# A change to a kernel

A Trainium2 kernel in raw Bass. Each change is traced through the code before it is run; then its result is given, and at the end why.

## The inputs

From the reference program:

~~~python
D_MODEL = 1024
BATCH = 1
SEQ = 512
DEPTH = 1
DEC_BATCH = 1
DEC_SEQ = 64
PAST_LEN = 1024
CHUNK = 64
D_MIX = D_MODEL
D_POOL = D_MIX // 2
POOL_WINDOWS = (2, 4, 8, 16)
N_POOL_GROUPS = len(POOL_WINDOWS)
POOL_GROUP_W = D_POOL // N_POOL_GROUPS
POOL_HIST = max(POOL_WINDOWS) - 1
D_FOX = D_MIX - D_POOL
FOX_HEADS = 8
FOX_HEAD_DIM = D_FOX // FOX_HEADS
Q_BLOCK = 128
N_MEM = 256
MEM_HEADS = 4
MEM_HEAD_DIM = D_MODEL // MEM_HEADS
D_FF = ((8 * D_MODEL // 3 + 127) // 128) * 128
CONV_W = 3
D_IN = D_POOL + 3 * D_FOX + FOX_HEADS
FORGET_BIAS = 3.0
EPS = 1e-6
kernel_name = 'hybrid_pool_fox_stream_encoder_step'
_drawn_inputs = setup_inputs
def setup_inputs(seed: int = 0) -> dict:
    key = jax.random.key(seed)
    ks = jax.random.split(key, 32)
    f32 = jnp.float32
    nrm = lambda k, shape, s: jax.random.normal(k, shape, f32) * s
    inp = {
        'x_prompt': nrm(ks[0], (BATCH, SEQ, D_MODEL), 1.0),
        'x_sample': nrm(ks[1], (DEC_BATCH, DEC_SEQ, D_MODEL), 1.0),
        'cache_fox_k': nrm(ks[2], (DEPTH, DEC_BATCH, PAST_LEN, FOX_HEADS, FOX_HEAD_DIM), 1.0),
        'cache_fox_v': nrm(ks[3], (DEPTH, DEC_BATCH, PAST_LEN, FOX_HEADS, FOX_HEAD_DIM), 1.0),
        'cache_fox_logf': jax.nn.log_sigmoid(FORGET_BIAS + nrm(ks[4], (DEPTH, DEC_BATCH, PAST_LEN, FOX_HEADS), 1.0)),
        'state_pool': nrm(ks[5], (DEPTH, DEC_BATCH, POOL_HIST, D_POOL), 1.0),
        'state_ffn_conv': nrm(ks[6], (DEPTH, DEC_BATCH, CONV_W - 1, D_FF), 1.0),
        'cache_mem_k': nrm(ks[7], (DEPTH, DEC_BATCH, N_MEM, MEM_HEADS, MEM_HEAD_DIM), 1.0),
        'cache_mem_v': nrm(ks[8], (DEPTH, DEC_BATCH, N_MEM, MEM_HEADS, MEM_HEAD_DIM), 1.0),
        'mem_prompt': nrm(ks[9], (BATCH, N_MEM, D_MODEL), 1.0),
        'g_mix': 1.0 + nrm(ks[10], (DEPTH, D_MODEL), 0.05),
        'w_in': nrm(ks[11], (DEPTH, D_MODEL, D_IN), D_MODEL ** -0.5),
        'b_f': FORGET_BIAS + nrm(ks[12], (DEPTH, FOX_HEADS), 0.5),
        'w_pool': nrm(ks[13], (DEPTH, N_POOL_GROUPS, POOL_GROUP_W, POOL_GROUP_W), POOL_GROUP_W ** -0.5),
        'pool_scale': 1.0 + nrm(ks[14], (DEPTH, D_POOL), 0.1),
        'w_o': nrm(ks[15], (DEPTH, D_MIX, D_MODEL), D_MIX ** -0.5),
        'g_xq': 1.0 + nrm(ks[16], (DEPTH, D_MODEL), 0.05),
        'g_mkv': 1.0 + nrm(ks[17], (DEPTH, D_MODEL), 0.05),
        'w_mq': nrm(ks[18], (DEPTH, D_MODEL, D_MODEL), D_MODEL ** -0.5),
        'w_mk': nrm(ks[19], (DEPTH, D_MODEL, D_MODEL), D_MODEL ** -0.5),
        'w_mv': nrm(ks[20], (DEPTH, D_MODEL, D_MODEL), D_MODEL ** -0.5),
        'w_mo': nrm(ks[21], (DEPTH, D_MODEL, D_MODEL), D_MODEL ** -0.5),
        'g_ffn': 1.0 + nrm(ks[22], (DEPTH, D_MODEL), 0.05),
        'w_up': nrm(ks[23], (DEPTH, D_MODEL, 2 * D_FF), D_MODEL ** -0.5),
        'conv_w': nrm(ks[24], (DEPTH, CONV_W, D_FF), CONV_W ** -0.5),
        'conv_b': nrm(ks[25], (DEPTH, D_FF), 0.01),
        'w_down': nrm(ks[26], (DEPTH, D_FF, D_MODEL), D_FF ** -0.5),
        'g_final': 1.0 + nrm(ks[27], (D_MODEL,), 0.05),
    }
    return inp
def setup_inputs(seed=0):
    import zlib
    import numpy as np
    out = dict(_drawn_inputs(seed))
    spreads = {}
    factors = {'cache_fox_logf': 3.535, 'g_xq': 8.0, 'conv_b': 8.0}
    for name, (base, spread) in spreads.items():
        noise = np.random.default_rng([zlib.crc32(name.encode()), seed]).standard_normal(out[name].shape)
        drawn = base * np.exp(spread * noise) if base else spread * noise
        out[name] = __import__('jax').numpy.asarray(drawn.astype(out[name].dtype))
    for name, factor in factors.items():
        out[name] = (out[name] * factor).astype(out[name].dtype)
    return out
~~~

## The kernel

This version passes the check below. Parts that the changes do not touch are left out, as marked.

~~~python
from contextlib import ExitStack
import concourse.bass as bass
from concourse import mybir
from concourse.alu_op_type import AluOpType as ALU
ACT = mybir.ActivationFunctionType
F32 = mybir.dt.float32
F32R = mybir.dt.float32r
X = mybir.AxisListType.X
P = 128
EPS = 1e-6
MASKED = -1e30
DMA_SCRATCH = 3072
class Tally:
    def __init__(self, sem):
        self.sem, self.now = sem, 0
# ... lines 16 to 18 left out
def build(nc, a, o):
    TP, D = a["x_prompt"].shape[1:]
    TS = a["x_sample"].shape[1]
    T = TP + TS
    H = T // 2
    KT = D // P
    PAST, HEADS, DH = a["cache_fox_k"].shape[2:]
    DFOX = HEADS * DH
    PAIRS = HEADS // 2
    NHIST, DPOOL = a["state_pool"].shape[2:]
    GROUPS = DPOOL // P
# ... lines 30 to 33 left out
    NT = TP // P
    CT = PAST // P
    KEYS = PAST + TS
    QSCALE = float(DH) ** -0.5
# ... lines 38 to 41 left out
    assert sum(c[1] for c in CHUNKS) == NF
    W_V, W_QK, W_U, W_O, W_MK, W_MV, W_MQ, W_MO = 0, 4, 12, 16, 24, 32, 40, 48
    A_QK, A_U, A_O, A_MQ, A_MO = 0, 8, 16, 24, 32
    W_UP, W_DOWN, A_UP, A_DOWN = [], [], [], []
    w_all, a_all = 56, 40
    for _, nf in CHUNKS:
        W_UP.append(w_all)
        W_DOWN.append(w_all + 2 * nf)
        A_UP.append(a_all)
        A_DOWN.append(a_all + 2 * nf)
        w_all += 2 * nf + KT
        a_all += 2 * nf + KT
# ... lines 54 to 69 stand in the diff
    decay_s_dram = nc.dram_tensor("decay_sample", (HEADS, KEYS), F32, kind="Internal").ap()
    ctx = ExitStack()
    with ctx:
        slab_bytes = (nc.sbuf_bytes_remaining - 96) // 32 * 32
        slab_at = (nc.sbuf_base + 31) // 32 * 32
        ctx.enter_context(nc.sbuf_tensor("slab", [P, slab_bytes // 4], F32))
        at = {}
        here = [0]
        def place(name, shape, dtype=F32):
            size = 4
            for s in shape[1:]:
                size *= s
            at[name] = here[0]
            here[0] += (size + 31) // 32 * 32
            assert here[0] <= slab_bytes, (name, here[0], slab_bytes)
            return nc.alloc_sbuf_tensor_at(name, shape, dtype, offset=slab_at + at[name])
        w_raw = [place(f"w_raw{s}", [P, D]) for s in range(2)]
        w_hi = [place(f"w_hi{s}", [P, D], F32R) for s in range(2)]
        w_lo = [place(f"w_lo{s}", [P, D], F32R) for s in range(2)]
        flat_a = [place(f"a_{s}", [P, KT * T + P - TS], F32R) for s in ("hi", "lo")]
        a_hi, a_lo = (x[:, 0:KT * T].rearrange("p (k t) -> p k t", k=KT) for x in flat_a)
# ... lines 91 to 93 left out
        causal = place("causal", [P, P])
# ... lines 95 to 111 left out
        phase = here[0]
        here[0] = at["b_lo"]
        decay_s = place("decay_s", [P, KEYS])
# ... lines 115 to 121 stand in the diff
        assert here[0] <= at["b_hi"] + 4 * GROUPS * T
        here[0] = phase
        v_both = place("v_both", [P, NT, HEADS, 2, DH], F32R)
        own_both = place("own_both", [TS, HEADS, 2, DH], F32R)
        q_hi = place("q_hi", [P, 2, 2 * T], F32R)
        q_lo = place("q_lo", [P, 2, 2 * T], F32R)
        Q_AT = (0, T + TS)
# ... lines 129 to 151 stand in the diff
        log_s = place("log_s", [HEADS, KEYS])
        ones_row = place("ones_row", [HEADS, KEYS])
# ... lines 154 to 156 left out
        wf_hi = place("wf_hi", [P, KT, P], F32R)
        wf_both = place("wf_both", [P, KT, P], F32R)
# ... lines 159 to 164 stand in the diff
        here[0] = at["b_lo"]
        xs_both = place("xs_both", [P, KT, P], F32R)
        vs_sum = place("vs_sum", [TS, DFOX])
        normed = place("normed", [P, 2, T])
        assert here[0] <= at["ident"]
        here[0] = phase
# ... lines 171 to 174 left out
        here[0] = mem_at
        diff_hi = place("diff_hi", [P, 2, T], F32R)
        diff_lo = place("diff_lo", [P, 2, T], F32R)
        here[0] = at["mem_lo"] + 4 * KT * MEM
        gate_tok = place("gate_tok", [P, NT + 1, HEADS])
        assert here[0] <= at["k_new"]
        here[0] = at["decay_p"]
# ... lines 182 to 185 left out
        here[0] = max(here[0], at["prob_p"])
# ... lines 187 to 189 left out
        here[0] = at["decay_p"]
        mem_squares = place("mem_squares", [P, MT, D])
        assert here[0] <= at["pool_tok"]
        here[0] = at["pt"]
# ... lines 194 to 198 left out
        here[0] = slab_bytes - 3 * 4 * T - 96
# ... lines 200 to 203 left out
        here[0] = at["gained"]
        spt = place("spt", [P, MT, MH, 2, TS], F32R)
        assert here[0] <= at["square_sum"]
        here[0] = at["square_sum"]
        mo_sample = place("mo_sample", [P, KT, TS])
        here[0] = at["a_hi"]
        mem_tok = place("mem_tok", [P, MT, D])
        here[0] = at["b_hi"]
        early_raw = [place(f"early_raw{s}", [P, D]) for s in range(2)]
        assert here[0] <= at["b_hi"] + 4 * (KT // 2) * T
        here[0] = at["b_lo"] + 4 * (KT // 2) * T
        ck_tok = place("ck_tok", [P, MT, D])
        assert here[0] <= at["ident"]
        here[0] = at["b_hi"] + 4 * (KT // 2) * T
        cv_tok = place("cv_tok", [P, MT, D])
        assert here[0] <= at["b_lo"]
        here[0] = mem_at
# ... lines 221 to 223 left out
        here[0] = mem_at + 2 * 4 * KT * MEM
# ... lines 225 to 230 left out
        here[0] = mem_at
# ... lines 232 to 244 left out
        ps = [ctx.enter_context(nc.psum_tensor(f"ps{n}", [P, 2, 512], F32)) for n in range(4)]
        ACC, SC, OB = ps[0:2], ps[2], ps[3]
        TB = [ps[1][:, 0], ps[1][:, 1]]
        def sem(name):
            return ctx.enter_context(nc.semaphore(name))
# ... lines 250 to 255 stand in the diff
        early_ready = sem("early_ready")
        consts_ready, masks_ready, masks_split = sem("consts_ready"), sem("masks_ready"), sem("masks_split")
# ... lines 258 to 275 left out
        decay_landed = [sem("decay_landed0"), sem("decay_landed1")]
        decay_s_landed = sem("decay_s_landed")
        decay_ready, decay_s_ready = [sem("decay_ready0"), sem("decay_ready1")], sem("decay_s_ready")
# ... lines 279 to 282 left out
        scores_done, scores_taken = sem("scores_done"), sem("scores_taken")
# ... lines 284 to 325 left out
        def project(slot, x_hi, x_lo, acc, feature_tiles, total, ready=None, late=1, first=0, last=None):
            last = total - 1 if last is None else last
            for k in feature_tiles:
                if ready is not None and k == total - late:
                    nc.tensor.wait_ge(*ready)
                c = slice(k * P, k * P + P)
                for w, x in ((w_hi, x_hi), (w_hi, x_lo), (w_lo, x_hi)):
                    for h in range(2):
                        mm = nc.tensor.matmul(acc[:, h, 0:H], w[slot][:, c], x[:, k, h * H:h * H + H],
                                              start=(k == first and w is w_hi and x is x_hi),
                                              stop=(k == last and w is w_lo))
            if feature_tiles[-1] == last:
                mm.then_inc(weight_used, 1)
# ... lines 339 to 344 left out
        def round_weights(eng, n, slot, late=False):
            fewer = 16 * MEMORY_EARLY if late or (isinstance(n, int) and n >= W_MQ) else 0
            eng.wait_ge(weight_landed[slot], (n // 2) * 16 + 16 - fewer if isinstance(n, int) else n * 8 + (16 - 8 * slot - fewer))
            if not isinstance(n, int) or n >= 2:
                eng.wait_ge(weight_used, n - 1)
            nc.scalar.activation(w_hi[slot][:], w_raw[slot][:], ACT.Copy).then_inc(weight_hi_ready, 1)
        def rest_of_weights(eng, n, slot):
            eng.wait_ge(weight_hi_ready, n + 1)
            nc.vector.tensor_tensor(w_lo[slot][:], w_raw[slot][:], w_hi[slot][:].bitcast(F32),
                                    ALU.subtract).then_inc(weight_lo_ready, 1)
        def minus(out, x, hi):
            return nc.vector.tensor_tensor(out, x, hi, ALU.subtract)
        def scaled_minus(out, x, scale, hi):
            return nc.vector.scalar_tensor_tensor(out, x, scale, hi, ALU.mult, ALU.subtract)
        def f32(x):
            return x.bitcast(F32)
# ... lines 361 to 375 left out
        def last_prob_turn(t):
            for b in range(t - 2, -1, -2):
                if TURNS[b][0] == "P":
                    return TURNS[b][1]
            return None
        def turns_of(s):
            j, e = divmod(s, ENTRIES)
# ... lines 383 to 396 stand in the diff
            return x[..., 1, :]
        def by_head(x):
            return x.rearrange("p (h d) -> p h d", d=DH)
        def output_of(g):
            j, e = divmod(g, ENTRIES)
            n = OUTPUTS * j + min(e // 2, OUTPUTS - 1)
# ... lines 403 to 409 stand in the diff
                return W_QK + 2 * (j + 2)
            return W_QK + 2 * (j + 1) + 1 if e == 1 and j >= 1 else None
# ... lines 412 to 414 left out
        U_ORDER = [3, 2, 1, 0]
# ... lines 416 to 418 left out
        def turn_shape(e):
            if e < 2 * NT:
# ... lines 421 to 433 stand in the diff
            return x.rearrange("p (g x q) -> p g x q", x=2, q=q)
        def window(engine, g, after, sums):
            src, end = u_all[:, g, :], U_S + TS
# ... lines 437 to 482 left out
        def _(sp):
            sp.dma_start(rows_in[0:KT, 0, :], a["g_mix"][0].rearrange("(k p) -> k p", p=P)).then_inc(g_mix_landed, 16)
            v_cols = slice(DPOOL + 2 * DFOX, DPOOL + 3 * DFOX)
            for t in range(NT + 1):
                x = a["x_prompt"][0, t * P:t * P + P, :] if t < NT else a["x_sample"][0]
                sp.dma_start(x_tok[0:x.shape[0], t, :], x).then_inc(x_landed[t], 16)
                if t == NT - 1:
                    sp.dma_start(w_raw[0][:, 0:DFOX], w_in[0:P, v_cols]).then_inc(weight_first_landed, 16)
            sp.dma_start(w_raw[0][:, DFOX:2 * DFOX], w_in[P:2 * P, v_cols]).then_inc(weight_landed[0], 16)
# ... lines 492 to 526 left out
            for i in range(2 * KT):
# ... lines 528 to 532 left out
                raw, landed, _ = memory_raw(i)
# ... lines 534 to 547 left out
        def _(pool):
            link = Tally(pool_link)
            def after(ins):
                link.inc(ins)
                pool.wait_ge(pool_link, link.now)
# ... lines 553 to 582 left out
            nc.gpsimd.memset(u_all[:, :, 0:NHIST], 0.0).then_inc(masks_ready, 1)
            pool.wait_ge(v_copied, NT + 1)
            pool.dma_start(o["fox_v_prompt"][0, 0].rearrange("(t p) h d -> p t (h d)", p=P), v_out[:, 0:NT, :]).then_inc(stored, 16)
            pool.dma_start(o["fox_v_sample"][0, 0].rearrange("t h d -> t (h d)"), v_out[0:TS, NT, :]).then_inc(stored, 16)
            pool.wait_ge(cum_ready, 2)
            pool.dma_start(decay_p_dram, cum_p[:]).then_inc(cum_stored, 16)
            pool.dma_start(decay_s_dram, cum_s[:]).then_inc(cum_stored, 16)
            pool.wait_ge(cum_stored, 32)
# ... lines 591 to 614 stand in the diff
                                        f32(hi_slots(vc_both[:])), ALU.subtract).then_inc(vc_ready, 1)
            def output_low(j):
                pool.wait_ge(o_hi_ready, j + 1)
                nc.gpsimd.tensor_tensor(b_lo[:, GROUPS + j, :], o_sum[j % 2][:], f32(b_hi[:, GROUPS + j, :]),
                                        ALU.subtract).then_inc(o_low_ready, 1)
            def mask_sample(j):
                pool.wait_ge(decay_s_landed, 32 * (j + 1))
                pool.wait_ge(masks_split, 2)
                nc.gpsimd.tensor_tensor(decay_s[:, PAST:KEYS], decay_s[:, PAST:KEYS], causal_s[:],
                                        ALU.add).then_inc(decay_s_ready, 1)
            def load_sample(j):
                if j >= 1:
                    pool.wait_ge(scores_taken, ENTRIES * j)
                for h in range(2):
                    row = decay_s_dram[2 * j + h:2 * j + h + 1, :]
                    pool.dma_start(decay_s[h * DH:h * DH + DH, :], row.partition_broadcast(DH)).then_inc(decay_s_landed, 16)
            def load_cache_k(j):
                heads = slice(2 * j, 2 * j + 2)
                if j >= 1:
                    pool.wait_ge(turn_done, TURN[("K", j - 1, 1)] + 1)
                pool.dma_start(kc_raw[:], a["cache_fox_k"][0, 0, :, heads, :].rearrange("(c p) h d -> p c (h d)", p=P)).then_inc(cache_k_landed, 16)
            def load_cache_v(j):
                heads = slice(2 * j, 2 * j + 2)
                if j >= 1:
                    pool.wait_ge(vc_ready, j)
                pool.dma_start(vc_raw[:], a["cache_fox_v"][0, 0, :, heads, :].rearrange("(c p) h d -> p c (h d)", p=P)).then_inc(cache_v_landed, 16)
# ... lines 641 to 643 left out
            load_cache_v(0)
            pool.wait_ge(v_free, NT + 1)
            load_sample(0)
# ... lines 647 to 665 stand in the diff
            pool.wait_ge(turn_done, TURN[("P", N_ENTRIES - 4)] + 1)
            pool.wait_ge(acc_free, A_U + 2)
            window(nc.gpsimd, U_ORDER[1], after, sums_of(1)).then_inc(window_ready, 1)
            pool.wait_ge(pv_done, N_ENTRIES)
            pool.dma_start(wp_raw[:], a["w_pool"][0].rearrange("g c d -> c g d")).then_inc(wp_landed, 16)
            pool.wait_ge(weight_used, W_O)
# ... lines 672 to 680 left out
            pool.wait_ge(weight_used, W_O + KT)
# ... lines 682 to 685 left out
            for t in range(MT):
                pool.wait_ge(kv_hi, MT + 1 + t)
                nc.gpsimd.tensor_tensor(mv_lo[:, 1, t, :], cv_tok[:, t, :], f32(mv_hi[:, 1, t, :]),
                                        ALU.subtract).then_inc(values_lo_by_gpsimd, 1)
            pool.wait_ge(kv_out, 4)
            pool.dma_start(o["mem_v_prompt"][0, 0].rearrange("(t p) h d -> p t (h d)", p=P), kv_tok[:]).then_inc(stored, 16)
            pool.wait_ge(acc_free, A_UP[0])
            pool.dma_start(g_final[:], a["g_final"].rearrange("(x d) -> x d", x=1).partition_broadcast(P)).then_inc(g_final_landed, 16)
# ... lines 694 to 697 left out
        def _(act):
            link = Tally(act_link)
            def after(ins):
                link.inc(ins)
                act.wait_ge(act_link, link.now)
            def copy(out, x, scale=1.0):
                return nc.scalar.activation(out, x, ACT.Copy, scale=scale)
# ... lines 705 to 713 left out
            def turned_hi(k):
                act.wait_ge(h_turned, k + 1)
                copy(a_hi[:, k, 0:TP], turn_bank(k), g_mix[:, k:k + 1]).then_inc(h_hi_ready, 1)
# ... lines 717 to 719 left out
            def normed_high(k):
                act.wait_ge(weight_used, k // 2 + 1)
# ... lines 722 to 770 left out
            for t in range(NT):
                bank, scale = ACC[t // 2][:, t % 2], stat[:, 48 + t:49 + t]
                copy(hi_slots(v_both[:, t]), by_head(bank), scale)
                copy(v_out[:, t, :], bank, scale).then_inc(v_copied, 1)
# ... lines 775 to 783 left out
            copy(v_out[0:TS, NT, :], vs_sum[:], scale).then_inc(v_copied, 1)
            def finish_q(j):
                n, b, acc = W_QK + 2 * j, j % 2, ACC[0]
                act.wait_ge(weight_used, n + 1)
                if j >= 2:
                    act.wait_ge(scores_done, ENTRIES * (j - 1))
                copy(by_half(q_hi[0:DH, b, 0:T]), halves(acc[0:DH]), QSCALE)
                for d, x in second_head(q_hi[DH:P, b], acc[DH:P]):
                    ins = copy(d, x, QSCALE)
                ins.then_inc(qk_hi_ready, 1)
            def finish_k(j):
                n, b, acc = W_QK + 2 * j + 1, j % 2, ACC[j == 0]
# ... lines 796 to 801 stand in the diff
            round_weights(act, 7, 1)
            def exponentials(s):
                j, e = divmod(s, ENTRIES)
                if e < 2 * NT:
                    act.wait_ge(scores_taken, s + 1)
# ... lines 807 to 809 left out
                elif e == ENTRIES - 1:
                    act.wait_ge(sample_min, j + 1)
                    nc.scalar.activation(prob_s[:], prob_s[:], ACT.Exp, bias=fox_stat[:, s, 3:4],
# ... lines 813 to 821 stand in the diff
                        act.wait_ge(pv_done, ENTRIES * j)
                    copy(hi_slots(vc_both[:]), vc_raw[:].rearrange("p c (h d) -> p (c h) d", h=2)).then_inc(vc_hi_ready, 1)
                if s < N_ENTRIES and e < ENTRIES - 1:
                    exponentials(s)
                for t in turns_of(s):
                    what = TURNS[t]
                    act.wait_ge(turn_done, t + 1)
                    if what[0] == "K":
                        if what[1] >= 1:
                            act.wait_ge(scores_done, ENTRIES * what[1])
# ... lines 832 to 842 left out
                if out is not None:
# ... lines 844 to 848 left out
                    copy(o_aux[DH:P, 0:2 * wide], OB[0:DH, n % 2, 0:2 * wide]).then_inc(o_aux_ready, 1)
                if pair_after(s) is not None:
                    j_o = pair_after(s)
                    act.wait_ge(o_free, OUTPUTS * (j_o + 1))
                    copy(b_hi[:, GROUPS + j_o, :], o_sum[j_o % 2][:]).then_inc(o_hi_ready, 1)
# ... lines 854 to 864 left out
            act.wait_ge(pv_done, N_ENTRIES)
# ... lines 866 to 1034 left out
        def _(dve):
            link = Tally(dve_link)
            add, mult, sub = ALU.add, ALU.mult, ALU.subtract
            def after(ins):
                link.inc(ins)
                dve.wait_ge(dve_link, link.now)
# ... lines 1041 to 1117 left out
            dve.wait_ge(weight_used, 4)
            nc.vector.tensor_copy(vs_sum[:], SC[TS:P, 0]).then_inc(vs_low, 1)
            dve.wait_ge(vs_low, 1)
            nc.vector.tensor_tensor(vs_sum[:], vs_sum[:], SC[0:TS, 0], add).then_inc(vs_ready, 1)
# ... lines 1122 to 1128 left out
            nc.vector.tensor_copy(by_half(z[:]), OB[GATE_LO:GATE_LO + HEADS, :, 0:H]).then_inc(gate_low, 1)
            dve.wait_ge(gate_low, 1)
            nc.vector.scalar_tensor_tensor(by_half(z[:]), OB[0:HEADS, :, 0:H], b_f[:], by_half(z[:]), add,
                                           add).then_inc(gate_dve, 1)
# ... lines 1133 to 1149 left out
            def finish_q(j):
                b, acc = j % 2, ACC[0]
                dve.wait_ge(qk_hi_ready, 2 * j + 1)
                scaled_minus(by_half(q_lo[0:DH, b, 0:T]), halves(acc[0:DH]), QSCALE, by_half(f32(q_hi[0:DH, b, 0:T])))
                for (d, x), (hi, _) in zip(second_head(q_lo[DH:P, b], acc[DH:P]), second_head(q_hi[DH:P, b], acc[DH:P])):
                    ins = scaled_minus(d, x, QSCALE, f32(hi))
                ins.then_inc(acc_free, 1)
            def finish_k(j):
# ... lines 1158 to 1163 stand in the diff
                nc.vector.tensor_copy(u_all[:, g, NHIST:NHIST + H], acc[:, 0, 0:H])
                nc.vector.tensor_copy(u_all[:, g, NHIST + H:NHIST + TP], acc[:, 1, 0:TP - H])
                nc.vector.tensor_copy(u_all[:, g, U_S:U_S + TS], acc[:, 1, TP - H:H]).then_inc(acc_free, 1)
            rest_of_weights(dve, 6, 0)
            finish_q(0)
            finish_k(0)
# ... lines 1170 to 1191 stand in the diff
                        before = prompt_entry_before(s, 4)
                        if before is not None:
                            dve.wait_ge(turn_done, TURN[("P", before)] + 1)
# ... lines 1195 to 1201 stand in the diff
                        if c == 0:
                            dve.wait_ge(decay_s_ready, j + 1)
                            if j >= 1:
                                dve.wait_ge(turn_done, TURN[("P", ENTRIES * j - 1)] + 1)
                        w = keys_of(e)
                        nc.vector.tensor_tensor_reduce(
                            prob_s[:, c * 512:c * 512 + w], SC[:, s % 2, 0:w], decay_s[:, c * 512:c * 512 + w],
                            -1.0, 3e38, add, ALU.min, fox_stat[:, s, 0:1]).then_inc(scores_taken, 1)
                        if c == 2:
                            dve.wait_ge(scores_taken, s + 1)
# ... lines 1212 to 1219 left out
                for t in turns_of(s):
                    what = TURNS[t]
                    dve.wait_ge(turn_hi_ready, t + 1)
                    if what[0] == "K":
                        c = slice(what[2] * 512, what[2] * 512 + 512)
                        minus(kc_lo[:, c], TB[t % 2], f32(kc_hi[:, c])).then_inc(turn_ready, 1)
# ... lines 1226 to 1230 left out
                if out is not None:
# ... lines 1232 to 1238 left out
                    nc.vector.tensor_tensor(x[:, :, 0], x[:, :, 0], y[:, :, 0], add).then_inc(o_part, 1)
# ... lines 1240 to 1243 left out
                    else:
                        for h in range(2):
                            ins = nc.vector.tensor_tensor(o_sum[j_o % 2][h * DH:h * DH + DH, TP:T], x[:, h, 0], x[:, h, 1], add)
                    ins.then_inc(o_free, 1)
                if pair_after(s) == PAIRS - 1:
# ... lines 1249 to 1256 stand in the diff
                total, u, d = sums_of(n)[g % 2], u_all[:, g, :], diff[:, n % 2, :]
                if n < 2:
                    dve.wait_ge(window_ready, n + 1)
# ... lines 1260 to 1270 left out
            def mixed_low(n):
                dve.wait_ge(diff_hi_ready, n + 1)
                minus(diff_lo[:, n % 2, :], diff[:, n % 2, :], f32(diff_hi[:, n % 2, :])).then_inc(diff_lo_ready, 1)
            def pool_result(n):
                g = U_ORDER[n]
                dve.wait_ge(pool_hi_ready, n + 1)
                scaled_minus(by_half(b_lo[:, g, :]), halves(pool_bank(n)), pool_scale[:, g:g + 1],
                             by_half(f32(b_hi[:, g, :]))).then_inc(acc_free, 1)
# ... lines 1279 to 1285 left out
            minus(wp_lo[:], wp_raw[:], f32(wp_hi[:])).then_inc(wp_ready, 1)
            finish_u(3, 1)
            dve.wait_ge(acc_free, A_U + 4)
# ... lines 1289 to 1432 left out
            for k, (f0, nf) in enumerate(CHUNKS):
                with dve.Fori(0, nf) as i:
# ... lines 1435 to 1438 left out
                    acc = ACC[0]
# ... lines 1440 to 1485 left out
        def _(pe):
            mm, turn = nc.tensor.matmul, nc.tensor.transpose
# ... lines 1488 to 1564 left out
            pe.wait_ge(weight_lo_ready, W_QK + 1)
# ... lines 1566 to 1571 left out
            pe.wait_ge(weight_lo_ready, W_QK + 2)
            pe.wait_ge(v_free, 4)
            project(1, a_hi, a_lo, ACC[1], range(KT), KT)
            for s in range(STEPS):
                j, e = divmod(s, ENTRIES)
                if s < N_ENTRIES:
                    b = j % 2
                    if s >= 2:
                        pe.wait_ge(scores_taken, s - 1)
                    else:
                        pe.wait_ge(gate_dve, 3)
                    if e == 0:
                        pe.wait_ge(acc_free, A_QK + 2 * j + 2)
# ... lines 1585 to 1590 left out
                    elif e < ENTRIES - 1:
                        c = slice((e - 2 * NT) * 512, (e - 2 * NT) * 512 + 512)
                        pe.wait_ge(turn_ready, TURN[("K", j, 1)] + 1)
                        for q, kk in ((q_hi, kc_hi), (q_hi, kc_lo), (q_lo, kc_hi)):
                            ins = mm(bank, q[:, b, TP:TP + P], kk[:, c], start=(q is q_hi and kk is kc_hi), stop=(q is q_lo))
                    else:
# ... lines 1597 to 1610 stand in the diff
                    project(0, a_hi, a_lo, ACC[0], LAST_FILL[e], KT)
                for t in turns_of(s):
                    what = TURNS[t]
# ... lines 1614 to 1619 left out
                    else:
# ... lines 1621 to 1625 left out
                        else:
                            p = prob_s[:, (e_t - 2 * NT) * 512:]
                            n_t = 4 if e_t < ENTRIES - 1 else 0
                        for c in range(n_t):
                            ins = turn(TB[t % 2][:, c * P:c * P + P], p[:, c * P:c * P + P], ident[:])
# ... lines 1631 to 1638 stand in the diff
                    pe.wait_ge(turn_ready, t + 1)
                    if eg in (0, 2, 4, 6, 8) and output_bank_free(n) is not None:
                        pe.wait_ge(o_free, output_bank_free(n))
# ... lines 1642 to 1646 left out
                    else:
                        pe.wait_ge(vc_ready, jg + 1)
                        last = eg == ENTRIES - 1
# ... lines 1650 to 1657 left out
            pe.wait_ge(weight_lo_ready, W_U + 4)
            pe.wait_ge(turn_ready, len(TURNS))
            project(1, a_hi, a_lo, ACC[1], range(KT), KT)
            def pool_map(n):
                g, bank = U_ORDER[n], pool_bank(n)
                pe.wait_ge(diff_lo_ready, n + 1)
                pe.wait_ge(acc_free, A_U + 4 + max(n - 1, 0))
# ... lines 1665 to 1907 left out
def declare(nc, shapes):
    a = {n: nc.dram_tensor(f"in_{n}", shapes[n], F32, kind="ExternalInput").ap() for n in _INS}
    depth, batch, _, heads, dh = shapes['cache_fox_k']
    _, tp, d = shapes['x_prompt']
# ... lines 1912 to 1933 left out
~~~

## The check

Each version is built for the chip and then run in the instruction-level simulator with its race detector on. The run must end, and the outputs must be finite and agree with the reference within bounds. A version can fail by a data race, a semaphore race, a deadlock, NaN or inf, wrong values, a read of memory that it has not written, or a refusal by the build. The simulator fills memory that was never written with NaN and refuses most reads of bytes that still belong to an earlier tile.

## Change 1, to the kernel above

~~~diff
--- before.py
+++ after.py
@@ -54,16 +54,24 @@
     GATE_LO = 32
     ENTRIES, LAG = 2 * NT + 3, 3
     N_ENTRIES = PAIRS * ENTRIES
+    def turn_step(g):
+        return g + LAG + (g % ENTRIES >= 2 * NT)
     TURNS = []
-    for s in range(N_ENTRIES + LAG):
+    for s in range(N_ENTRIES + LAG + 1):
         j, e = divmod(s, ENTRIES)
         if j < PAIRS and e in (2, 5):
             TURNS.append(("K", j, 0 if e == 2 else 1))
-        if s >= LAG:
-            TURNS.append(("P", s - LAG))
+        TURNS += [("P", g) for g in range(N_ENTRIES) if turn_step(g) == s]
     TURN = {what: n for n, what in enumerate(TURNS)}
-    FILL = {0: (0, [0, 1]), 1: (0, [2, 3]), 2: (0, [4]), 3: (0, [5]), 4: (0, [6, 7]),
-            6: (1, [0, 1, 2]), 7: (1, [3]), 8: (1, [4, 5]), 9: (1, [6, 7])}
+    UNITS = [4, 4, 3, 3, 3, 3, 3, 3, 3, 3]
+    for j in range(1, PAIRS):
+        UNITS += [3, 4, 4, 1, 1, 4, 3, 3, 3, 3, 3]
+    assert sum(UNITS) == 16 * 2 * PAIRS
+    UNIT_AT = [sum(UNITS[:s]) for s in range(len(UNITS) + 1)]
+    def fill_units(s):
+        return range(UNIT_AT[s], UNIT_AT[s + 1]) if s < len(UNITS) else ()
+    def halves_after(s):
+        return [u // KT for u in fill_units(s - 1) if u % KT == KT - 1] if s >= 1 else []
     LAST_FILL = {0: [0, 1], 1: [2, 3], 2: [4, 5], 3: [6, 7]}
     decay_p_dram = nc.dram_tensor("decay_prompt", (HEADS, TP), F32, kind="Internal").ap()
     x_dram = nc.dram_tensor("x_by_feature", (P, KT * T), F32, kind="Internal").ap()
@@ -115,7 +123,7 @@
         prob_s = place("prob_s", [P, KEYS])
         assert here[0] <= at["b_lo"] + 4 * GROUPS * T
         here[0] = at["b_hi"]
-        decay_row = place("decay_row", [P, 2, TP])
+        vc_raw = place("vc_raw", [P, CT, P])
         o_aux = place("o_aux", [P, 4 * P])
         o_sum = [inv_rms, place("o_sum", [P, T])]
         fox_stat = place("fox_stat", [P, N_ENTRIES, 4])
@@ -129,23 +137,25 @@
         k_hi = place("k_hi", [P, 2, T], F32R)
         k_lo = place("k_lo", [P, 2, T], F32R)
         k_new = place("k_new", [P, PAIRS, T])
-        DIAGONAL = [(t * (t + 1)) // 2 for t in range(NT + 1)]
-        decay_p = place("decay_p", [P, 2, DIAGONAL[NT], P])
+        RUN, ROW = [0, 2, 4, 7], 7
+        decay_p = place("decay_p", [P, 2, ROW + NT, P])
         prob_p = place("prob_p", [P, 4, TP])
         pt = place("pt", [P, 2, NT, 2, P], F32R)
         vc_both = place("vc_both", [P, CT * 2, 2, DH], F32R)
         kc_hi = place("kc_hi", [P, PAST], F32R)
         kc_lo = place("kc_lo", [P, PAST], F32R)
         kc_raw = place("kc_raw", [P, CT, P])
-        vc_raw = place("vc_raw", [P, CT, P])
+        here[0] = (slab_bytes - 4 * GROUPS * (NHIST + TP + NHIST + TS)) // 32 * 32
         u_all = place("u_all", [P, GROUPS, NHIST + TP + NHIST + TS])
         U_S = NHIST + TP + NHIST
         here[0] = at["decay_p"]
         x_tok = place("x_tok", [P, NT + 1, D])
         square = place("square", [P, D])
         x_gained_s = place("x_gained_s", [P, KT, TS])
+        here[0] = at["decay_p"]
+        v_out = place("v_out", [P, NT + 1, DFOX])
+        assert here[0] <= at["prob_p"]
         here[0] = at["prob_p"]
-        v_out = place("v_out", [P, NT + 1, DFOX])
         z = place("z", [HEADS, T])
         z_abs = place("z_abs", [HEADS, T])
         z_min = place("z_min", [HEADS, T])
@@ -159,6 +169,7 @@
         cl_tok = place("cl_tok", [P, CT, HEADS])
         rows_in = place("rows_in", [P, 3, P])
         hist_tok = place("hist_tok", [16, DPOOL])
+        assert here[0] <= at["u_all"]
         here[0] = at["b_hi"]
         x_keep = place("x_keep", [P, KT, T])
         assert here[0] <= at["b_lo"]
@@ -250,6 +261,7 @@
         weight_landed = [sem("weight_landed0"), sem("weight_landed1")]
         weight_hi_ready, weight_lo_ready, weight_used = sem("weight_hi_ready"), sem("weight_lo_ready"), sem("weight_used")
         acc_free = sem("acc_free")
+        half_done, half_hi_ready, half_free = sem("half_done"), sem("half_hi_ready"), sem("half_free")
         x_landed = [sem(f"x_landed{t}") for t in range(NT + 1)]
         g_mix_landed = sem("g_mix_landed")
         rows_landed, more_rows_landed, small_landed = sem("rows_landed"), sem("more_rows_landed"), sem("small_landed")
@@ -383,14 +395,29 @@
             found = []
             if j < PAIRS and e in (2, 5):
                 found.append(TURN[("K", j, 0 if e == 2 else 1)])
-            if s >= LAG and s - LAG < N_ENTRIES:
-                found.append(TURN[("P", s - LAG)])
+            found += [TURN[("P", g)] for g in (s - LAG - 1, s - LAG) if 0 <= g < N_ENTRIES and turn_step(g) == s]
             return found
+        def values_of(s):
+            return [g for g in (s - LAG - 2, s - LAG - 1) if 0 <= g < N_ENTRIES and turn_step(g) + 1 == s]
+        def ended_before(s, back):
+            for g in (s - LAG - back - 1, s - LAG - back):
+                if 0 <= g < N_ENTRIES and g % ENTRIES in (1, 3, 5, 7, ENTRIES - 1) and turn_step(g) + back == s:
+                    return g
+            return None
         OUTPUTS = 5
         def second_head(q, acc):
             at_p = Q_AT[1]
             return [(q[:, at_p:at_p + H], acc[:, 0, 0:H]), (q[:, at_p + H:at_p + TP], acc[:, 1, 0:TP - H]),
                     (q[:, T:T + TS], acc[:, 1, TP - H:H])]
+        def half_task(i):
+            n, half = W_QK + 2 + i // 2, i % 2
+            return n, half, (n - W_QK) // 2, (n - W_QK) % 2
+        def query_pieces(q, acc, half):
+            at_p = Q_AT[1] + half * H
+            first = [(q[0:DH, half * H:half * H + H], acc[0:DH, half, 0:H])]
+            if half == 0:
+                return first + [(q[DH:P, at_p:at_p + H], acc[DH:P, 0, 0:H])]
+            return first + [(q[DH:P, at_p:at_p + TP - H], acc[DH:P, 1, 0:TP - H]), (q[DH:P, T:T + TS], acc[DH:P, 1, TP - H:H])]
         def hi_slots(x):
             return x[..., 0, :]
         def lo_slots(x):
@@ -403,7 +430,7 @@
             return n, OB[:, n % 2]
         def output_bank_free(n):
             return None if n < 2 else n - 1
-        STEPS = N_ENTRIES + LAG + 3
+        STEPS = N_ENTRIES + LAG + 4
         def weights_after(s):
             j, e = divmod(s, ENTRIES)
             if e == 7 and j < PAIRS:
@@ -421,13 +448,11 @@
                 return P, (e % NT + 1) * P
             return (P, 4 * P) if e < ENTRIES - 1 else (TS, P)
         def output_after(s):
-            g = s - LAG - 2
-            if g < 0 or g >= N_ENTRIES or g % ENTRIES not in (1, 3, 5, 7, ENTRIES - 1):
-                return None
-            return output_of(g)[0], g
+            g = ended_before(s, 2)
+            return None if g is None else (output_of(g)[0], g)
         def pair_after(s):
-            g = s - LAG - 3
-            return g // ENTRIES if g >= 0 and g % ENTRIES == ENTRIES - 1 else None
+            g = ended_before(s, 3)
+            return g // ENTRIES if g is not None and g % ENTRIES == ENTRIES - 1 else None
         def output_parts(n):
             return (2 * P, P) if n % OUTPUTS < OUTPUTS - 1 else (P, TS)
         def groups_of(x, q):
@@ -591,24 +616,25 @@
             pool.wait_ge(stored, 32)
             pool.wait_ge(x_saved, 16)
             def load_decay(j, h):
-                if j == 1 and h == 0:
-                    pool.wait_ge(scores_taken, NT)
-                elif j >= 1:
-                    pool.wait_ge(decay_ready[h], j - (h == 0))
+                if j >= 1:
+                    pool.wait_ge(scores_taken, ENTRIES * (j - 1) + NT * (h + 1))
                 row = decay_p_dram[2 * j + h:2 * j + h + 1, :]
-                pool.dma_start(decay_row[:, h, :], row.partition_broadcast(P)).then_inc(decay_landed[h], 16)
+                pool.dma_start(decay_p[:, h, ROW:ROW + NT, :].rearrange("p c q -> p (c q)"),
+                               row.partition_broadcast(P)).then_inc(decay_landed[h], 16)
             def expand_decay(j, h):
                 pool.wait_ge(decay_landed[h], 16 * (j + 1))
-                if j >= 1:
-                    pool.wait_ge(scores_taken, ENTRIES * (j - 1) + NT * (h + 1))
-                for t in range(NT):
-                    d = DIAGONAL[t]
-                    if t:
-                        nc.gpsimd.tensor_copy(decay_p[:, h, d:d + t, :].rearrange("p c q -> p (c q)"),
-                                              decay_row[:, h, 0:t * P])
-                    ins = nc.gpsimd.tensor_tensor(decay_p[:, h, d + t, :], decay_row[:, h, t * P:t * P + P],
-                                                  causal[:], ALU.add)
-                ins.then_inc(decay_ready[h], 1)
+                runs = decay_p[:, h]
+                for t in (1, 2):
+                    nc.gpsimd.tensor_copy(runs[:, RUN[t]:RUN[t] + t, :], runs[:, ROW:ROW + t, :])
+                nc.gpsimd.tensor_tensor(runs[:, 0:ROW:NT - 1, :], runs[:, ROW:ROW + NT - 1, :],
+                                        causal[:].unsqueeze(1).to_broadcast([P, NT - 1, P]), ALU.add)
+                last = runs[:, ROW + NT - 1, :]
+                nc.gpsimd.tensor_tensor(last, last, causal[:], ALU.add).then_inc(decay_ready[h], 1)
+            def weights_low(n):
+                pool.wait_ge(weight_hi_ready, n + 1)
+                pool.wait_ge(weight_lo_ready, n)
+                nc.gpsimd.tensor_tensor(w_lo[n % 2][:], w_raw[n % 2][:], f32(w_hi[n % 2][:]),
+                                        ALU.subtract).then_inc(weight_lo_ready, 1)
             def cache_values_low(j):
                 pool.wait_ge(vc_hi_ready, j + 1)
                 nc.gpsimd.tensor_tensor(lo_slots(vc_both[:]), vc_raw[:].rearrange("p c (h d) -> p (c h) d", h=2),
@@ -647,19 +673,22 @@
             expand_decay(0, 1)
             mask_sample(0)
             for j in range(PAIRS):
+                if j >= 1:
+                    weights_low(W_QK + 2 * j + 3)
+                    mask_sample(j)
                 if j + 1 < PAIRS:
                     load_decay(j + 1, 0)
                     load_cache_k(j + 1)
+                cache_values_low(j)
                 if j >= 1:
                     output_low(j - 1)
-                cache_values_low(j)
                 if j + 1 < PAIRS:
+                    load_cache_v(j + 1)
+                    weights_low(W_QK + 2 * j + 4)
                     expand_decay(j + 1, 0)
                     load_decay(j + 1, 1)
-                    load_cache_v(j + 1)
                     expand_decay(j + 1, 1)
                     load_sample(j + 1)
-                    mask_sample(j + 1)
             pool.wait_ge(scores_taken, N_ENTRIES - 3)
             pool.wait_ge(acc_free, A_U + 1)
             window(nc.gpsimd, U_ORDER[0], after, sums_of(0)).then_inc(window_ready, 1)
@@ -796,6 +825,25 @@
                 act.wait_ge(weight_used, n + 1)
                 copy(by_half(k_hi[:, b, :]), halves(acc))
                 copy(by_half(k_new[:, j, :]), halves(acc)).then_inc(qk_hi_ready, 1)
+            def finish_half(i):
+                n, half, j, keys = half_task(i)
+                if n >= W_U:
+                    return
+                b, acc = j % 2, ACC[0]
+                if half == 0:
+                    act.wait_ge(half_done, i // 2 + 1)
+                else:
+                    act.wait_ge(weight_used, n + 1)
+                if keys:
+                    c = slice(half * H, half * H + H)
+                    copy(k_hi[:, b, c], acc[:, half, 0:H])
+                    ins = copy(k_new[:, j, c], acc[:, half, 0:H])
+                else:
+                    if j >= 2:
+                        act.wait_ge(scores_done, ENTRIES * (j - 1))
+                    for d, x in query_pieces(q_hi[:, b], acc, half):
+                        ins = copy(d, x, QSCALE)
+                ins.then_inc(half_hi_ready, 1)
             round_weights(act, 6, 0)
             finish_q(0)
             finish_k(0)
@@ -813,9 +861,8 @@
                                          scale=-1.0, accum_out=fox_stat[:, s, 1:2]).then_inc(exp_done, 1)
             for s in range(STEPS):
                 j, e = divmod(s, ENTRIES)
-                if e in (5, 10) and j < PAIRS:
-                    if j + 1 < PAIRS:
-                        (finish_q, finish_k)[e // 10](j + 1)
+                for i in halves_after(s):
+                    finish_half(i)
                 if e == 6 and j < PAIRS:
                     act.wait_ge(cache_v_landed, 16 * (j + 1))
                     if j >= 1:
@@ -1158,6 +1205,27 @@
                 b, acc = j % 2, ACC[j == 0]
                 dve.wait_ge(qk_hi_ready, 2 * j + 2)
                 minus(by_half(k_lo[:, b, :]), halves(acc), by_half(f32(k_hi[:, b, :]))).then_inc(acc_free, 1)
+            def finish_half(i):
+                n, half, j, keys = half_task(i)
+                b, acc = j % 2, ACC[0]
+                if n >= W_U:
+                    g = U_ORDER[n - W_U]
+                    if half == 0:
+                        dve.wait_ge(half_done, i // 2 + 1)
+                        ins = nc.vector.tensor_copy(u_all[:, g, NHIST:NHIST + H], acc[:, 0, 0:H])
+                    else:
+                        dve.wait_ge(weight_used, n + 1)
+                        nc.vector.tensor_copy(u_all[:, g, NHIST + H:NHIST + TP], acc[:, 1, 0:TP - H])
+                        ins = nc.vector.tensor_copy(u_all[:, g, U_S:U_S + TS], acc[:, 1, TP - H:H])
+                else:
+                    dve.wait_ge(half_hi_ready, i + 1)
+                    if keys:
+                        c = slice(half * H, half * H + H)
+                        ins = minus(k_lo[:, b, c], acc[:, half, 0:H], f32(k_hi[:, b, c]))
+                    else:
+                        for (d, x), (hi, _) in zip(query_pieces(q_lo[:, b], acc, half), query_pieces(q_hi[:, b], acc, half)):
+                            ins = scaled_minus(d, x, QSCALE, f32(hi))
+                ins.then_inc(acc_free if half else half_free, 1)
             def finish_u(n, slot):
                 g, acc = U_ORDER[n], ACC[slot]
                 dve.wait_ge(weight_used, W_U + n + 1)
@@ -1170,22 +1238,17 @@
             rest_of_weights(dve, 7, 1)
             for s in range(STEPS):
                 j, e = divmod(s, ENTRIES)
-                if e in (5, 10) and j < PAIRS:
-                    if j + 1 < PAIRS:
-                        (finish_q, finish_k)[e // 10](j + 1)
-                    else:
-                        finish_u(e // 10, 0)
+                for i in halves_after(s):
+                    finish_half(i)
                 if s < N_ENTRIES:
                     dve.wait_ge(scores_done, s + 1)
                     if s < NT:
                         if e == 0:
                             dve.wait_ge(decay_landed[0], 16)
-                        d = DIAGONAL[e]
-                        if e:
-                            nc.vector.tensor_copy(decay_p[:, 0, d:d + e, :].rearrange("p c q -> p (c q)"),
-                                                  decay_row[:, 0, 0:e * P])
-                        after(nc.vector.tensor_tensor(decay_p[:, 0, d + e, :], decay_row[:, 0, e * P:e * P + P],
-                                                      causal[:], add))
+                        runs = decay_p[:, 0]
+                        if e in (1, 2):
+                            nc.vector.tensor_copy(runs[:, RUN[e]:RUN[e] + e, :], runs[:, ROW:ROW + e, :])
+                        after(nc.vector.tensor_tensor(runs[:, RUN[e] + e, :], runs[:, ROW + e, :], causal[:], add))
                     elif e in (0, NT):
                         dve.wait_ge(decay_ready[e // NT], j + (e == NT))
                     if e < 2 * NT:
@@ -1195,7 +1258,7 @@
                         w = keys_of(e)
                         nc.vector.tensor_tensor_reduce(
                             prob_p[:, prompt_slot(s), 0:w], SC[:, s % 2, 0:w],
-                            decay_p[:, e // NT, DIAGONAL[e % NT]:DIAGONAL[e % NT + 1], :].rearrange("p c q -> p (c q)"),
+                            decay_p[:, e // NT, RUN[e % NT]:RUN[e % NT] + e % NT + 1, :].rearrange("p c q -> p (c q)"),
                             -1.0, 3e38, add, ALU.min, fox_stat[:, s, 0:1]).then_inc(scores_taken, 1)
                     else:
                         c = e - 2 * NT
@@ -1249,8 +1312,10 @@
                     dve.wait_ge(o_hi_ready, PAIRS)
                     minus(b_lo[:, GROUPS + PAIRS - 1, :], o_sum[(PAIRS - 1) % 2][:],
                           f32(b_hi[:, GROUPS + PAIRS - 1, :])).then_inc(o_low_last, 1)
-                if weights_after(s) is not None:
-                    rest_of_weights(dve, weights_after(s), weights_after(s) % 2)
+                n = weights_after(s)
+                if n is not None and n >= W_U + 2:
+                    dve.wait_ge(weight_lo_ready, n)
+                    rest_of_weights(dve, n, n % 2)
             def mix(n):
                 g = U_ORDER[n]
                 w = 2 ** (g + 1)
@@ -1597,14 +1662,24 @@
                         for q, kk in ((q_hi, k_hi), (q_hi, k_lo), (q_lo, k_hi)):
                             ins = mm(bank[:, 0:TS], q[:, b, TP:TP + P], kk[:, b, TP:T], start=(q is q_hi and kk is k_hi), stop=(q is q_lo))
                     ins.then_inc(scores_done, 1)
-                if j < PAIRS and e in FILL:
-                    which, tiles = FILL[e]
-                    n = W_QK + 2 * (j + 1) + which
-                    if tiles[0] == 0:
-                        pe.wait_ge(weight_lo_ready, n + 1)
-                        pe.wait_ge(acc_free, A_QK + 2 * (j + 1) + which)
-                    project(n % 2, a_hi, a_lo, ACC[0], tiles, KT)
-                elif j == PAIRS and e in LAST_FILL:
+                for u in fill_units(s):
+                    n, half, _, _ = half_task(u // KT)
+                    k = u % KT
+                    if k == 0:
+                        if half == 0:
+                            pe.wait_ge(weight_lo_ready, n + 1)
+                        if n == W_QK + 2:
+                            pe.wait_ge(acc_free, A_QK + 2)
+                        elif half == 0:
+                            pe.wait_ge(half_free, n - W_QK - 2)
+                        else:
+                            pe.wait_ge(acc_free, A_QK + n - W_QK)
+                    for w, x in ((w_hi, a_hi), (w_hi, a_lo), (w_lo, a_hi)):
+                        ins = mm(ACC[0][:, half, 0:H], w[n % 2][:, k * P:k * P + P], x[:, k, half * H:half * H + H],
+                                 start=(k == 0 and w is w_hi and x is a_hi), stop=(k == KT - 1 and w is w_lo))
+                    if k == KT - 1:
+                        ins.then_inc(weight_used if half else half_done, 1)
+                if j == PAIRS and e in LAST_FILL:
                     if e == 0:
                         pe.wait_ge(weight_lo_ready, W_U + 3)
                         pe.wait_ge(acc_free, A_U + 2)
@@ -1631,8 +1706,7 @@
                         if n_t == 0:
                             ins = turn(TB[t % 2][0:TS, 0:P], p[:, 0:TS], ident[:])
                     ins.then_inc(turn_done, 1)
-                g = s - LAG - 1
-                if 0 <= g < N_ENTRIES:
+                for g in values_of(s):
                     jg, eg = divmod(g, ENTRIES)
                     t = TURN[("P", g)]
                     n, bank = output_of(g)
~~~

### Trace

1. Hunks in order.
- `turn_step` moves sample turns one step later. FILL becomes `UNITS`.
- `vc_raw` replaces `decay_row` at `b_hi`.
- `decay_p` goes to 11 blocks per head, `u_all` to the slab end, `v_out` onto `decay_p`, with `z` and its successors at `prob_p`. A new assert bounds `hist_tok`.
- Semaphores `half_done`, `half_hi_ready` and `half_free` are new.
- `turns_of`, `values_of`, `ended_before` and `STEPS` change.
- Pool gains direct decay loads, `weights_low` and a new loop order.
- ACT and DVE gain `finish_half`. DVE loses `rest_of_weights` for n below 14.
- PE fills by half banks and loops over `values_of`.

Constants: NT=4, ENTRIES=11, N_ENTRIES=44, T=576, H=288, KT=8.

2. UNITS: 4+4+8·3=32, and each later pair 3+4+4+1+1+4+15=32, so 128 = 16·2·4. It has 43 entries. Unit 15 (n=6 ends) falls in step 4, 31 (n=7) in step 9, 47 (n=8) in step 15, 63 in step 20 and 127 (n=13) in step 42. `halves_after(43)` still sees step 42. No half lacks a finisher.

3. Accumulator reuse. Half 0 and half 1 are separate banks of ACC[0].
- n=6 waits `acc_free` 10, which `finish_q(0)` and `finish_k(0)` supply.
- n=7 half 0 waits `half_free` 1 (n=6 half 0). Half 1 waits `acc_free` 11 (n=6 half 1).
- n=13 half 1 waits 17, given by n=12. LAST_FILL waits A_U+2=18, given by n=13.
- ACT waits `half_done` i//2+1 or `weight_used` n+1, and DVE then waits `half_hi_ready` i+1. For n≥12 ACT returns and DVE waits on PE itself.

No two engines meet in a bank.

4. Query/key buffers. The query for pair 2 overwrites b=0. ACT waits `scores_done` ≥ 11, exactly pair 0, and the key pieces follow on the same queue. `k_lo` follows through `half_hi_ready`. PE at step 11 waits `acc_free` 12, met by n=7 half 1 in DVE step 10. Query pieces cover both heads: 288 columns, then 224 plus 64.

5. Could `weight_lo_ready` be met by the wrong increment? DVE does 6 and 7, Pool 8 through 13, DVE 14 onward. `pool.wait_ge(weight_lo_ready, n)` and DVE's `wait_ge(weight_lo_ready, n)` chain the two. Pool's n=8 waits `weight_hi_ready` 9, whose ACT copy waited `weight_used` 7, so PE has released `w_lo[0]`. The operands are SBUF, legal for GpSimd.

6. Pool order against deadlock.
- For j=0: `scores_taken` 4, K turn (step 5), `vc_hi_ready` 1 (ACT step 6), n=8 (ACT step 7), `scores_taken` 8, then 11. PE first needs n=8 at step 10, and `load_sample` comes after it.
- For j=1: n=9 is rounded at step 12 and needed at step 15. `mask_sample(1)` is needed at step 19. The K turn is step 16, `vc_hi_ready` 2 is step 17 and `o_hi_ready` 1 is step 17 (14+3). n=10 is rounded at step 18 and needed at step 21. `expand_decay(2,0)` is needed at step 22.
- For j=3: n=13 is rounded at step 34 and needed at step 37. DVE's n=14 at step 40 then finds 14.

Every producer precedes its consumer's step.

7. Turns. g=8, 9, 10 go to steps 12, 13, 14, and g=11 also to 14. TURNS and `turns_of(14)` both list 10 before 11. `values_of(15)` is [10, 11]. Do the two `pt` slots block? With alternating slots, turn 12 would need value 10, which PE issues in step 15 after turn 12; value 10 waits for turn 10's ready and for `vc_ready` 1, neither of which needs turn 12, so no cycle. Output g=10 is step 16, its pair step 17 and g=12's output step 17, so one output per step. For g=43: turn 47, value 48, output 49, pair 50. STEPS=51 reaches it. The exact `pt` waits are left out.

8. `prob_s` is rewritten at step 19 after `turn_done` for g=10. ACT's `vc_both` overwrite waits `pv_done` 11. Both follow the new positions.

9. Decay layout. RUN gives blocks 0; 2-3; 4-6; 7-10. Diagonals 0, 3, 6 are `0:ROW:NT-1`, fed from rows 7, 8, 9. Block 10 gets its mask in place. Copies fill 2 and 4-5 from unmasked rows 7-8. Block 1 is unread. The DVE version for pair 0, head 0 yields the same blocks. Removing the `decay_ready` wait from the load leaves `scores_taken` 11(j−1)+4(h+1), after the last reader of that head; for h=1 DVE had waited `decay_ready`. Values are right.

10. New tenants. `vc_raw` lies over `x_keep`; `pool.wait_ge(x_saved, 16)` precedes `load_cache_v(0)` on Pool, and refills wait `vc_ready`. `v_out` is 10240 bytes in 11264 and lies over x_tok's first half. `pool.wait_ge(stored, 32)` precedes the decay load. V needs transposed x, which suggests x_tok is spent, though the square reads are left out.

11. Offsets from `decay_p`: x_tok 0-20480, square to 24576, x_gained_s to 26624. New z starts at 11264, log_s spans 18176-22528, ones_row 22528-26880. Formerly z began at 20480 and log_s at 27392, so log_s and ones_row now cover x_tok's tail, square and x_gained_s. Is either written while those are live? The writers are in left-out lines; the printed lines neither show nor exclude an early write. The early DMA target rows_in begins past 26880 and stays clear.

12. `u_all` takes 9696 bytes. Its former end was decay_p+60896 within the slab, so the new start is at least about 51200 minus rounding; kc_raw ends at 48128. The assert covers hist_tok. Other early tenants of the slab end are not shown.

13. Printed lines show no certain fault. The riskiest shown access is the decay DMA into `decay_p` over `v_out`, closed by `pool.wait_ge(stored, 32)`. The open risk is a data race through step 11's shifted `ones_row` and `log_s`. The forecast is a pass, with a race as the chief alternative.

Verdict before the run: it passes the check (chance of passing: 66 in 100).

### Result

The version passed the check. It also gave the right result on a Trainium2 chip.

## Why change 1 passed

A near version read memory that it had not written, or went out of bounds:

~~~text
RuntimeError: Attempt to read data for sbuf tensor wf_both_109 (id: 67) accessed memory that's potentially conflicting with
  - u_all_95 (line 93, 
~~~

From that version to this one:

~~~diff
--- before.py
+++ after.py
@@ -153,6 +153,8 @@
         square = place("square", [P, D])
         x_gained_s = place("x_gained_s", [P, KT, TS])
+        here[0] = at["decay_p"]
+        v_out = place("v_out", [P, NT + 1, DFOX])
+        assert here[0] <= at["prob_p"]
         here[0] = at["prob_p"]
-        v_out = place("v_out", [P, NT + 1, DFOX])
         z = place("z", [HEADS, T])
         z_abs = place("z_abs", [HEADS, T])
@@ -168,4 +170,5 @@
         rows_in = place("rows_in", [P, 3, P])
         hist_tok = place("hist_tok", [16, DPOOL])
+        assert here[0] <= at["u_all"]
         here[0] = at["b_hi"]
         x_keep = place("x_keep", [P, KT, T])
~~~

The place that decided is the slab end. `u_all` is now placed from `slab_bytes`, while the chain `z`, `log_s`, `ones_row`, `wf_both`, `hist_tok` grows towards it. `u_all` takes 9696 bytes; the old layout put it 51200 bytes after `decay_p`, and since it fitted, the new start is at least 51200.

In the near version `v_out` (10240 bytes) still headed the chain at `prob_p`, so `z` began at 21504 and `wf_both` ended at 45312 plus the buffers whose lines are left out. The message names `wf_both` and `u_all` as conflicting: the chain had reached `u_all`. The likely writer is an early write to `u_all`, such as the memset; the message does not name the instruction.

Here `v_out` goes over `decay_p` (10240 in 11264, checked by `assert here[0] <= at["prob_p"]`) and `z` starts at 11264, so everything after it sits 10240 lower. `assert here[0] <= at["u_all"]`, after `hist_tok`, proves at build that the chain ends below `u_all`. The new overlay is safe against the decay load, because `pool.wait_ge(stored, 32)` first sees both `v_out` stores finished. The rule, that the simulator refuses most reads of one tile where another has overwritten its bytes, comes from the check's description and the message.

The trace in hindsight. The forecast was right. Step 12 decided the real risk with "The assert covers hist_tok", but only briefly; step 13 ranked the decay load over `v_out` as riskiest, not the chain meeting `u_all`. Steps 3 and 4 give false `acc_free` counts, each 8 too high: the code has `A_QK` 0 and `A_U` 8, so n=6 waits 2, n=7 half 1 waits 3, n=13 half 1 waits 9, LAST_FILL waits 10 and PE at step 11 waits 4. The producers named there supply these counts, so the conclusions stand. The fill counts (128 units, 43 entries), the 11264-byte `decay_p`, and `log_s` at 18176 recount correctly. Step 10's "suggests x_tok is spent" was a guess, and step 11 rested on left-out writers; the pass settles both for the simulator, and the chip gave the right result. The `pt` waits of step 7 and the other early tenants of step 12 were also unseen; the run found no fault there.

To carry over. When a buffer is moved to the slab end, add up every overlay chain that grows towards it, early-phase ones included, and look for a build-time assert on the last member of the chain.
